# A change to a kernel

A Trainium2 kernel in Tile. Each change is traced through the code before it is run; then its result is given, and at the end why.

## The inputs

From the reference program:

~~~python
D_MODEL = 1024
BATCH = 1
SEQ = 1024
DEPTH = 1
FOURIER_GROUPS = 4
FOURIER_GROUP_DIM = 128
D_FOURIER = FOURIER_GROUPS * FOURIER_GROUP_DIM
D_CONV = D_MODEL
CONV_WIDTH = 3
N_BRANCHES = 2
D_IN_PROJ = D_FOURIER + 3 * D_CONV + N_BRANCHES * D_MODEL
N_EXPERTS = 16
EC_CAPACITY = 2
D_EXPERT = 2048
N_MOD = 6
RMS_EPS = 1e-6
kernel_name = "hybrid_fourier_shortconv_ecmoe_block"
_drawn_inputs = setup_inputs
def setup_inputs(seed: int = 0) -> dict:
    key = jax.random.key(seed)
    ks = jax.random.split(key, 20)
    f32 = jnp.float32
    nrm = lambda k, shape, scale: (jax.random.normal(k, shape, f32) * scale).astype(f32)
    D = D_MODEL
    return {
        "x": nrm(ks[0], (BATCH, SEQ, D), 1.0),
        "c": nrm(ks[1], (BATCH, D), 1.0),
        "w_ada": nrm(ks[2], (DEPTH, D, N_MOD * D), 0.5 * D ** -0.5),
        "b_ada": nrm(ks[3], (DEPTH, N_MOD * D), 0.02),
        "g_norm_mix": 1.0 + nrm(ks[4], (DEPTH, D), 0.02),
        "w_in": nrm(ks[5], (DEPTH, D, D_IN_PROJ), D ** -0.5),
        "b_gate": nrm(ks[6], (DEPTH, N_BRANCHES * D), 0.02),
        "w_fourier": nrm(ks[7], (DEPTH, D_FOURIER, D), D_FOURIER ** -0.5),
        "w_conv": nrm(ks[8], (DEPTH, CONV_WIDTH, D_CONV), CONV_WIDTH ** -0.5),
        "w_conv_out": nrm(ks[9], (DEPTH, D_CONV, D), D_CONV ** -0.5),
        "w_o": nrm(ks[10], (DEPTH, D, D), D ** -0.5),
        "g_norm_moe": 1.0 + nrm(ks[11], (DEPTH, D), 0.02),
        "w_router": nrm(ks[12], (DEPTH, D, N_EXPERTS), D ** -0.5),
        "b_router": nrm(ks[13], (DEPTH, N_EXPERTS), 0.01),
        "w_gate_e": nrm(ks[14], (DEPTH, N_EXPERTS, D, D_EXPERT), D ** -0.5),
        "w_up_e": nrm(ks[15], (DEPTH, N_EXPERTS, D, D_EXPERT), D ** -0.5),
        "w_down_e": nrm(ks[16], (DEPTH, N_EXPERTS, D_EXPERT, D), D_EXPERT ** -0.5),
        "g_final": 1.0 + nrm(ks[17], (D,), 0.02),
    }
def setup_inputs(seed=0):
    import zlib
    import numpy as np
    out = dict(_drawn_inputs(seed))
    spreads = {}
    factors = {'b_ada': 2.846,
     'g_norm_mix': 7.05,
     'b_gate': 8.0,
     'g_norm_moe': 53.294,
     'b_router': 64.0,
     'g_final': 8.56,
     'w_fourier': 3.914}
    for name, (base, spread) in spreads.items():
        noise = np.random.default_rng([zlib.crc32(name.encode()), seed]).standard_normal(out[name].shape)
        drawn = base * np.exp(spread * noise) if base else spread * noise
        out[name] = __import__('jax').numpy.asarray(drawn.astype(out[name].dtype))
    for name, factor in factors.items():
        out[name] = (out[name] * factor).astype(out[name].dtype)
    return out
~~~

## The kernel

This version passes the check below. Parts that the changes do not touch are left out, as marked.

~~~python
import numpy as np
import concourse.bass as bass
import concourse.tile as tile
from concourse import mybir
F32 = mybir.dt.float32
F32R = mybir.dt.float32r
BF16 = mybir.dt.bfloat16
I32 = mybir.dt.int32
AF = mybir.ActivationFunctionType
OP = mybir.AluOpType
AX = mybir.AxisListType
PSUM = bass.MemoryType.PSUM
P = 128
D = 1024
S = 1024
KD = D // P
ST = S // P
NE = 16
DE = 2048
EPS = 1e-6
CAP = 2 * S // NE
STEPS0 = [(32 * i, 32) for i in range(6)]
STEPS1 = [(192 + 4 * i, 4) for i in range(15)]
NJS = 192 + 60
NRA, NRB, NRC, NWO = 9, 5, 3, 6
NWS = 3
NSH = 7
FIN = ((7, 0), (7, 2), (6, 4), (2, 6))
def host_tables():
    f = {}
    p = np.arange(P)
    f["ident"] = np.eye(P)
    f["ones"] = np.ones((P, P))
    f["tri"] = (p[:, None] < p[None, :]).astype(np.float64)
    f["slot"] = np.broadcast_to(p[None, :] - 999.0, (P, P))
    f["tok"] = np.stack([np.broadcast_to(np.arange(ST)[None, :], (P, ST)),
                         np.broadcast_to(p[:, None], (P, ST))], 2).reshape(P, 2 * ST)
    f["neghalf"] = np.full((P, 2), -0.5)
    f["nmask"] = np.where(p % 64, 1.0, 0.0)[:, None]
    f["alts"] = np.stack([(-1.0) ** p, np.zeros(P)], 1)
    f["one2"] = np.broadcast_to(np.array([[1.0, 0.0]]), (P, 2))
    f["altk"] = np.broadcast_to(((-1.0) ** np.arange(512))[None, :], (P, 512))
    c = np.arange(P)[:, None]
    nrm = 1.0 / np.sqrt(1024.0 * 128.0)
    m = np.arange(66)[None, :]
    ang = 2 * np.pi * ((c * m) % 128) / 128
    f["dfte"] = np.where(m <= 64, np.cos(ang), 0.0) * nrm
    f["dfto"] = (np.sin(ang) * nrm)[:, 0:64]
    seg, col, parts = {}, 0, []
    for k, v in f.items():
        seg[k] = (col, col + v.shape[1])
        col += v.shape[1]
        parts.append(np.asarray(v, np.float32))
    s = np.arange(512)[:, None]
    k = np.arange(512)[None, :]
    ang = 2 * np.pi * ((s * k) % 1024) / 1024
    idx = np.zeros((P, 4), np.int64)
    r = np.arange(64)
    for pr in range(2):
        for h in range(2):
            g = 2 * pr + h
            idx[64 * h + r, 2 * pr] = g * 128 + r
            idx[64 * h + r, 2 * pr + 1] = g * 128 + (128 - r) % 128
    js = [np.arange(1 << b) << (30 - b * (i + 1)) for b, n in ((5, 6), (2, 15)) for i in range(n)]
    idx = np.concatenate([idx, np.broadcast_to(np.concatenate(js)[None, :], (P, NJS))], 1)
    return (seg, np.ascontiguousarray(np.concatenate(parts, 1)),
            np.cos(ang).astype(np.float32), np.sin(ang).astype(np.float32),
            np.ascontiguousarray(idx.astype(np.int32)))
SEG, TF, TCOS, TSIN, TIDX = host_tables()
class Block:
    def __init__(self, tc, io, out, dbg=None):
        self.tc = tc
        self.nc = tc.nc
        self.io = io
        self.out = out
        self.dbg = dbg or {}
    def split(self, hi, lo, src):
        self.nc.scalar.activation(hi, src, AF.Copy)
        self.nc.vector.tensor_tensor(lo, src, hi, op=OP.subtract)
    def seg(self, name):
        a, b = SEG[name]
        return self.io["tf"][:, a:b]
    def mm3(self, outs, lhs, rhs, first=True, last=True):
        nc = self.nc
        lh, ll = lhs
        for n, o in enumerate(outs):
            rh, rl = rhs[n]
            nc.tensor.matmul(o, lhsT=lh, rhs=rh, start=first, stop=False)
        for n, o in enumerate(outs):
            rh, rl = rhs[n]
            nc.tensor.matmul(o, lhsT=lh, rhs=rl, start=False, stop=False)
        for n, o in enumerate(outs):
            rh, rl = rhs[n]
            nc.tensor.matmul(o, lhsT=ll, rhs=rh, start=False, stop=last)
    def ramp(self, pool, tmp):
        nc = self.nc
        io = self.io
        b = self.B
        hf = pool.tile([P, KD, 512], F32, name="hf")
        hg = pool.tile([P, 4, 512], F32, name="hg")
        A = self.cpool.tile([P, KD], F32, name="scale")
        B = self.cpool.tile([P, KD], F32, name="shift")
        def load_x(t):
            x = tmp.tile([P, D], F32, name="x", bufs=4)
            nc.sync.dma_start(out=x, in_=io["x"][0, t * P:(t + 1) * P, :])
            return x
        def norm(x):
            sq = tmp.tile([P, D], BF16, name="sq")
            ss = pool.tile([P, 1], F32, name="ss", bufs=4)
            nc.scalar.activation(sq, x, AF.Square, accum_out=ss)
            rs = self.rstd(pool, ss, "x")
            d = pool.tile([P, P], F32, name="diag", bufs=4)
            nc.vector.tensor_scalar(d, self.ident, rs, None, op0=OP.mult)
            return x, d
        def turn(xs, k):
            ps = self.pss.tile([P, 512], F32, name="sm")
            for i, (x, d) in enumerate(xs):
                nc.tensor.matmul(ps[:, i * P:(i + 1) * P], lhsT=x[:, k * P:(k + 1) * P], rhs=d, start=True, stop=True)
            return ps
        def load_ada(h):
            ws = []
            for k in range(KD):
                w = self.ld.tile([P, 2, 512], F32, name="ld")
                nc.sync.dma_start(out=w, in_=io["w_ada"][0, k * P:(k + 1) * P, 0:2048]
                                  .rearrange("p (a h n) -> p h a n", a=2, h=2)[:, h])
                yield w
        def ada(h):
            acc = tmp.tile([P, 2, 512], F32, name="acc", bufs=2)
            for k, w in enumerate(load_ada(h)):
                if k == 0:
                    nc.vector.tensor_scalar(acc, w, self.cact[:, 0:1], None, op0=OP.mult)
                else:
                    nc.vector.scalar_tensor_tensor(acc, in0=w, scalar=self.cact[:, k:k + 1], in1=acc,
                                                   op0=OP.mult, op1=OP.add)
            return acc
        def modulation(h, acc):
            ps = self.pss.tile([P, 512], F32, name="sm")
            for a in range(2):
                for j in range(4):
                    nc.tensor.matmul(ps[:, 4 * a + j:4 * a + j + 1], lhsT=acc[:, a, j * P:(j + 1) * P],
                                     rhs=self.ones[:, 0:1], start=True, stop=True)
            hs = slice(4 * h, 4 * h + 4)
            nc.vector.tensor_tensor(B[:, hs], ps[:, 0:4], self.bada[:, hs], op=OP.add)
            nc.vector.tensor_tensor(A[:, hs], ps[:, 4:8], self.bada[:, 8 + 4 * h:12 + 4 * h], op=OP.add)
            nc.vector.scalar_tensor_tensor(A[:, hs], in0=A[:, hs], scalar=1.0, in1=self.gmix[:, hs],
                                           op0=OP.add, op1=OP.mult)
        def shape(h, k, q):
            if k % 2:
                nc.scalar.activation(h, h, AF.Identity, scale=A[:, k:k + 1], bias=B[:, k:k + 1])
                nc.scalar.activation(q[0][:, k % 4, :], h, AF.Copy)
            else:
                nc.scalar.activation(q[0][:, k % 4, :], h, AF.Identity, scale=A[:, k:k + 1], bias=B[:, k:k + 1])
                nc.vector.tensor_scalar(h, h, A[:, k:k + 1], B[:, k:k + 1], op0=OP.mult, op1=OP.add)
            nc.vector.tensor_tensor(q[1][:, k % 4, :], h, q[0][:, k % 4, :], op=OP.subtract)
        def halfprod(ps, w, q, first):
            for k in range(4):
                for i, (x, y) in enumerate(((w[0], q[0]), (w[0], q[1]), (w[1], q[0]))):
                    nc.tensor.matmul(ps, lhsT=x[:, k, :], rhs=y[:, k, :], start=first and k == 0 and i == 0,
                                     stop=not first and k == 3 and i == 2)
        def split_w(i, h, a):
            hi = self.wsp.tile([P, 4, P], F32R, name="wh")
            lo = self.wsp.tile([P, 4, P], F32R, name="wl")
            self.split(hi, lo, self.wpair[i][h][:, :, a * P:a * P + P])
            return hi, lo
# ... lines 165 to 179 left out
        pn = [[self.pab.tile([P, 512], F32, name=n) for n in ("pa", "pb", "pc")] for _ in range(2)]
# ... lines 181 to 196 left out
        for k in range(4):
            t1 = self.wsum.tile([P, 512], F32, name="s")
# ... lines 199 to 203 left out
        for k in range(4, 8):
            h22 = pool.tile([P, 512], F32, name="h22")
# ... lines 206 to 216 left out
        pn = [self.pab.tile([P, 512], F32, name=n) for n in ("pa", "pb")]
# ... lines 218 to 222 left out
    def sums(self, hf, hg):
        nc = self.nc
        b = self.B
        for k in range(4):
            t3 = hg[:, k, :]
            self.split(b["t3"][0][:, k, :], b["t3"][1][:, k, :], t3)
            nc.vector.tensor_tensor(hf[:, k, :], t3, hf[:, k, :], op=OP.add)
            self.split(b["t2"][0][:, k, :], b["t2"][1][:, k, :], hf[:, k, :])
            nc.vector.tensor_tensor(hf[:, k + 4, :], hf[:, k + 4, :], hf[:, k, :], op=OP.subtract)
            self.split(b["t4"][0][:, k, :], b["t4"][1][:, k, :], hf[:, k + 4, :])
    def load_pair(self, i, halves=(0, 1)):
        if i >= len(self.pairs):
            return
        nc = self.nc
        c0 = self.pairs[i]
        r = self.wpair.setdefault(i, {})
        for h in halves:
            if h not in r:
                r[h] = self.ld.tile([P, 4, 256], F32, name="ld")
                nc.sync.dma_start(out=r[h], in_=self.io["w_in"][0, 512 * h:512 * h + 512, c0:c0 + 256]
                                  .rearrange("(k p) n -> p k n", p=P))
    def split_pair(self, i):
        nc = self.nc
        self.load_pair(i)
        r = self.wpair.pop(i)
        r0, r1 = r[0], r[1]
        a11, a21, a12, a22 = r0[:, :, 0:P], r0[:, :, P:256], r1[:, :, 0:P], r1[:, :, P:256]
        def sp(x):
            hi = self.wsp.tile([P, 4, P], F32R, name="wh")
            lo = self.wsp.tile([P, 4, P], F32R, name="wl")
            self.split(hi, lo, x)
            return hi, lo
        def tt(x, y, op):
            o = self.wsum.tile([P, 4, P], F32, name="s")
            nc.vector.tensor_tensor(o, x, y, op=op)
            return o
# ... lines 259 to 266 left out
        yield sp(a22)
    def prod(self, o, a, b, first, last):
        nc = self.nc
        for k in range(4):
            for i, (x, y) in enumerate(((a[0], b[0]), (a[0], b[1]), (a[1], b[0]))):
                nc.tensor.matmul(o, lhsT=x[:, k, :], rhs=y[:, k, :], start=first and k == 0 and i == 0,
                                 stop=last and k == 3 and i == 2, skip_group_check=True)
    def project(self, i, c12, c21, c22):
        nc = self.nc
        w = self.split_pair(i)
        B = self.B
        pa = self.pab.tile([P, 512], F32, name="pa")
        pb = self.pab.tile([P, 512], F32, name="pb")
        pc = self.pab.tile([P, 512], F32, name="pc")
        p1 = self.p15.tile([P, 512], F32, name="p1")
        p5 = self.p15.tile([P, 512], F32, name="p5")
# ... lines 283 to 299 left out
    def fold_u(self, g, p0, p1):
        nc = self.nc
        u1 = self.p15.tile([P, 512], F32, name=("p1", "p5")[g % 2])
        nc.scalar.activation(u1, p1, AF.Copy)
        eo = self.ld.tile([P, D], F32, name="ld")
        nc.vector.tensor_copy(eo[:, 0:1], p0[:, 0:1])
        nc.vector.memset(eo[:, 512:513], 0.0)
        nc.vector.tensor_tensor(eo[:, 1:512], p0[:, 1:512], u1[:, 511:0:-1], op=OP.add)
        nc.vector.tensor_tensor(eo[:, 513:1024], p0[:, 1:512], u1[:, 511:0:-1], op=OP.subtract)
        nc.vector.tensor_copy(self.u512[:, g:g + 1], u1[:, 0:1])
        nc.gpsimd.dma_start(out=self.eo_d[g * P:(g + 1) * P, :], in_=eo)
    def ada_rest(self, pool, q):
        nc = self.nc
        io = self.io
        acc = pool.tile([P, D], F32, name="acc")
# ... lines 315 to 317 left out
        for k in range(KD):
            w = self.ld.tile([P, D], F32, name="ld")
# ... lines 320 to 323 left out
        row = pool.tile([1, D], F32, name="acc")
        for i in range(2):
            ps = self.pss.tile([P, 512], F32, name="sm")
            nc.tensor.matmul(ps[0:1, :], lhsT=self.ones[:, 0:1], rhs=acc[:, i * 512:i * 512 + 512],
                             start=True, stop=True)
            nc.scalar.activation(row[:, i * 512:(i + 1) * 512], ps[0:1, :], AF.Copy)
        nc.gpsimd.dma_start(out=self.mod_d[0:1, q * D:(q + 1) * D], in_=row)
    def conv(self, pool, n, i):
        nc = self.nc
        def pair(i, t, o=0):
            return self.project(i, t[:, 0, 512 + o:1024 + o], t[:, 1, o:512 + o], t[:, 1, 512 + o:1024 + o])
        v = pool.tile([P, 2, S], F32, name="q", bufs=2)
        pa = pair(i, v)
        nc.scalar.activation(v[:, 0, 0:512], pa, AF.Copy)
        cv = pool.tile([P, 2, S + 2], F32, name="cv")
# ... lines 339 to 344 left out
        t = pool.tile([P, 2, S], F32, name="q", bufs=2)
# ... lines 346 to 352 left out
        b = pool.tile([P, 2, S], F32, name="q", bufs=2)
# ... lines 354 to 356 left out
        nc.vector.tensor_tensor(t[:, 1, :], b[:, 1, :], t[:, 1, :], op=OP.mult)
        nc.gpsimd.dma_start(out=self.cv_d[256 * n:256 * n + 256, :].rearrange("(h p) s -> p h s", p=P), in_=t)
    def gate(self, pool, n, i):
        nc = self.nc
        t = pool.tile([P, 2, S], F32, name="q", bufs=2)
        pa = self.project(i, t[:, 0, 512:1024], t[:, 1, 0:512], t[:, 1, 512:1024])
        nc.scalar.activation(t[:, 0, 0:512], pa, AF.Sigmoid, bias=self.bgate[:, 2 * n:2 * n + 1])
        nc.scalar.activation(t[:, 0, 512:1024], t[:, 0, 512:1024], AF.Sigmoid, bias=self.bgate[:, 2 * n:2 * n + 1])
        nc.scalar.activation(t[:, 1, :], t[:, 1, :], AF.Sigmoid, bias=self.bgate[:, 2 * n + 1:2 * n + 2])
        nc.gpsimd.dma_start(out=self.sg_d[256 * n:256 * n + 256, :].rearrange("(h p) s -> p h s", p=P), in_=t)
    def fourier(self, pool, tmp):
        nc = self.nc
        io = self.io
        a, b = SEG["alts"][0], SEG["altk"][1]
        rf = tmp.tile([P, b - a], F32, name="rf")
        nc.gpsimd.dma_start(out=rf, in_=io["tf"][:, a:b])
        rr = tmp.tile([P, b - a], F32R, name="rr")
        nc.vector.tensor_copy(rr, rf)
        r = {n: rr[:, SEG[n][0] - a:SEG[n][1] - a] for n in ("alts", "one2", "altk")}
        idx = tmp.tile([P, 4], I32, name="fidx")
        nc.gpsimd.dma_start(out=idx, in_=io["ti"][:, 0:4])
        nmask = tmp.tile([P, 1], F32, name="nmask")
        nc.gpsimd.dma_start(out=nmask, in_=self.seg("nmask"))
        eos = []
        raws = {}
        def load_table(n):
            raws[n] = []
            for i in range(2):
                raw = self.ld.tile([P, 2, 512], F32, name="ld")
                nc.sync.dma_start(out=raw, in_=io[n][256 * i:256 * i + 256, :].rearrange("(k p) n -> p k n", p=P))
                raws[n].append(raw)
        for g in range(4):
            eo = self.ld.tile([P, D], F32, name="ld")
            nc.sync.dma_start(out=eo, in_=self.eo_d[g * P:(g + 1) * P, :])
            eos.append(eo)
        load_table("cos")
        vl = tmp.tile([P, 4, 96], F32, name="vl")
        rl = tmp.tile([1, 96], F32, name="rl")
# ... lines 395 to 397 left out
        def table(n):
            hi = pool.tile([P, 4, 512], F32R, name=n + "hi")
            lo = pool.tile([P, 4, 512], F32R, name=n + "lo")
            for i in range(2):
                self.split(hi[:, 2 * i:2 * i + 2, :], lo[:, 2 * i:2 * i + 2, :], raws[n][i])
            tab[n] = (hi, lo)
        pparts, qparts = [], []
        vs = {}
        def channel(g):
            pr, h = g // 2, g % 2
            if h == 0:
                vs[pr] = ([tmp.tile([P, 4, P], F32R, name="ve" + x, bufs=2) for x in "hl"],
                          [tmp.tile([P, 4, P], F32R, name="vo" + x, bufs=2) for x in "hl"],
                          [tmp.tile([1, P], F32R, name="row" + x, bufs=2) for x in "hl"])
# ... lines 412 to 414 left out
            eo = self.psm.tile([P, 2, 4, P], F32, name="mm")
# ... lines 416 to 421 left out
            rw = self.pss.tile([P, 512], F32, name="sm")
# ... lines 423 to 429 left out
        def posq(pr):
            vo = vs[pr][1]
            q = self.psm.tile([P, S], F32, name="mm")[:, 0:512]
            for st in range(4):
                self.mm3([q], (vo[0][:, st, :], vo[1][:, st, :]), [(tab["sin"][0][:, st, :], tab["sin"][1][:, st, :])],
                         first=(st == 0), last=(st == 3))
            qh = pool.tile([P, 512], F32R, name=f"q{pr}h")
            ql = pool.tile([P, 512], F32R, name=f"q{pr}l")
            self.split(qh, ql, q)
            qparts.append((qh, ql))
# ... lines 440 to 452 left out
        vlr = [tmp.tile([P, 4, 96], F32R, name="vl" + x) for x in "hl"]
        rlr = [tmp.tile([1, 96], F32R, name="rl" + x) for x in "hl"]
# ... lines 455 to 461 left out
        wp = [pool.tile([P, 2, D], F32R, name="cos" + x) for x in ("hi", "lo")]
        wm = [pool.tile([P, 2, D], F32R, name="sin" + x) for x in ("hi", "lo")]
        for pr in range(2):
            fb = []
            for i in range(2):
                x = self.ld.tile([P, D], F32, name="ld")
# ... lines 468 to 471 left out
            w = self.ld.tile([P, D], F32, name="ld")
# ... lines 473 to 476 left out
        wl = self.ld.tile([P, D], F32, name="ld")[0:96, :]
# ... lines 478 to 481 left out
        wls = pool.tile([96, D], F32R, name="wls")
# ... lines 483 to 485 left out
    def load_cv(self, k):
        t = self.ld.tile([P, S], F32, name="ld")
        self.nc.sync.dma_start(out=t, in_=self.cv_d[k * P:(k + 1) * P, :])
        self.split(self.chi[:, k, :], self.clo[:, k, :], t)
    def load_wc(self, j):
        if j >= KD or j in self.wc:
            return
        nc = self.nc
        raw = self.ld.tile([P, KD, P], F32, name="ld")
        nc.sync.dma_start(out=raw, in_=self.io["w_conv_out"][0, :, j * P:(j + 1) * P].rearrange("(k p) n -> p k n", p=P))
        hi = self.wsp.tile([P, KD, P], F32R, name="whi")
        lo = self.wsp.tile([P, KD, P], F32R, name="wlo")
        self.split(hi, lo, raw)
        self.wc[j] = (hi, lo)
    def merge(self, j):
# ... lines 501 to 505 left out
        ps = self.psm.tile([P, S], F32, name="mm")
# ... lines 507 to 511 left out
        sb = self.ld.tile([P, S], F32, name="ld")
        nc.sync.dma_start(out=sb, in_=self.sg_d[D + j * P:D + (j + 1) * P, :])
        sa = self.ld.tile([P, S], F32, name="ld")
        nc.sync.dma_start(out=sa, in_=self.sg_d[js, :])
        nc.vector.tensor_tensor(sb, ps, sb, op=OP.mult)
        pq = self.psm.tile([P, 1024], F32, name="mm")
        ny = self.pss.tile([P, 512], F32, name="sm")
# ... lines 519 to 532 left out
    def merge_out(self, pool, j, js, pq, ny, sa, sb):
        nc = self.nc
        qs = pool.tile([P, 512], F32, name="qs")
        nc.scalar.activation(qs, pq[:, 512:1024], AF.Copy)
        ya = pool.tile([P, S], F32, name="ya")
        nc.vector.tensor_tensor(ya[:, 0:512], pq[:, 0:512], qs, op=OP.subtract)
        nc.vector.tensor_copy(ya[:, 512:513], ny[:, 0:1])
        nc.vector.tensor_tensor(ya[:, 1023:512:-1], pq[:, 1:512], qs[:, 1:512], op=OP.add)
        nc.vector.tensor_tensor(ya, ya, sa, op=OP.mult)
        nc.vector.tensor_tensor(ya, ya, sb, op=OP.add)
        nc.gpsimd.dma_start(out=self.z_d[js, :], in_=ya)
        return ya
    def load_wo(self, pool, k):
        raw = pool.tile([P, D], F32, name="ld")
        self.nc.sync.dma_start(out=raw, in_=self.io["w_o"][0, k * P:(k + 1) * P, :])
        self.nc.gpsimd.tensor_tensor(raw, raw, self.gm, op=OP.mult)
        return raw
    def consts(self, pool, tmp):
        nc = self.nc
        self.ident = pool.tile([P, P], F32, name="ident")
        nc.scalar.dma_start(out=self.ident, in_=self.seg("ident"))
        self.vrow = tmp.tile([72, P], F32, name="vrow")
        io = self.io
        r = 0
        for name, n in (("c", 8), ("b_ada", 16), ("b_gate", 16), ("w_conv", 24), ("g_norm_mix", 8)):
# ... lines 558 to 560 left out
            if name == "w_conv":
                src = src[0].rearrange("w (a b) -> (w a) b", b=P)
            else:
                src = src.rearrange("o (a b) -> (o a) b", b=P)
            nc.scalar.dma_start(out=self.vrow[r:r + n, :], in_=src)
            r += n
        ps = self.pss.tile([P, 512], F32, name="sm")
        nc.tensor.transpose(ps[:, 0:72], self.vrow, self.ident[0:72, 0:72])
        self.col = pool.tile([P, 72], F32, name="col")
        nc.vector.tensor_copy(self.col, ps[:, 0:72])
        self.cact = pool.tile([P, 8], F32, name="cact")
# ... lines 572 to 574 left out
        for n in ("ones", "neghalf", "dfte", "dfto"):
            a, b = SEG[n]
            t = pool.tile([P, b - a], F32, name=n)
            nc.scalar.dma_start(out=t, in_=self.seg(n))
            setattr(self, n, t)
    def rstd(self, pool, ss, name):
        nc = self.nc
        n = ss.shape[1]
        ms = pool.tile([P, n], F32, name=name + "ms")
        nc.vector.tensor_scalar(ms, ss, 1.0 / D, EPS, op0=OP.mult, op1=OP.add)
        rs = pool.tile([P, n], F32, name=name + "rs", bufs=2)
        nc.gpsimd.tensor_tensor(rs, ms, self.neghalf[:, 0:n], op=OP.pow)
        return rs
    def posdft(self, pool, v, row, cos, r, m, nm):
        nc = self.nc
        mm = self.psm.tile([P, S], F32, name="mm")
        ps, p5 = mm[:, 0:512], mm[:, 512:1024]
        vh, vl = v
        for st in range(4):
            self.mm3([ps[0:m, :]], (vh[:, st, :], vl[:, st, :]), [(cos[0][:, st, :], cos[1][:, st, :])],
                     first=(st == 0), last=False)
        for i, x in enumerate(row):
            nc.tensor.matmul(ps[0:m, :], lhsT=x, rhs=r["altk"][0:1, :], start=False, stop=(i == 1))
# ... lines 598 to 604 left out
        if nm == "l":
            st = pool.tile([96, 514], F32R, name="lst")
# ... lines 607 to 611 left out
        hi = pool.tile([P, 514], F32R, name=nm + "h")
        lo = pool.tile([P, 514], F32R, name=nm + "l")
# ... lines 614 to 616 left out
    def mix_start(self, pool, wpool, woraw, ya, last):
        nc = self.nc
        io = self.io
        def load_z(t, k1=KD):
            ts = slice(t * P, (t + 1) * P)
            zr = self.ld.tile([P, KD, P], F32, name="ld")
            nc.sync.dma_start(out=zr[:, 0:k1, :], in_=self.z_d[0:k1 * P, ts].rearrange("(k p) s -> p k s", p=P))
            return zr
        def split_z(zr, k1=KD):
            z = [pool.tile([P, KD, P], F32R, name="z" + x, bufs=2) for x in "hl"]
            self.split(z[0][:, 0:k1, :], z[1][:, 0:k1, :], zr[:, 0:k1, :])
            return z
        def split_wo(k):
            self.split(self.wo[0][:, k, :], self.wo[1][:, k, :], woraw[k])
        self.wo = [wpool.tile([P, KD, D], F32R, name="wo" + x) for x in "hl"]
        def fill(k, ya):
            for t in range(2):
                self.split(zs[t][0][:, k, :], zs[t][1][:, k, :], ya[:, t * P:t * P + P])
# ... lines 635 to 637 left out
        for k in range(4):
            split_wo(k)
        ya = last()
        fill(KD - 1, ya)
        for k in range(4, KD):
            split_wo(k)
        self.mixo = (split_z, load_z, zs)
    def mix_out(self, pool):
        nc = self.nc
        io = self.io
        split_z, load_z, zs = self.mixo
        def turn(x2):
            xth = pool.tile([P, KD, P], F32R, name="hth")
            xtl = pool.tile([P, KD, P], F32R, name="htl")
            pt = self.psm.tile([P, KD, P], F32, name="mm")
            for hf in range(2):
                hs = slice(4 * hf, 4 * hf + 4)
                for k in range(4 * hf, 4 * hf + 4):
                    nc.tensor.transpose(pt[:, k, :], x2[:, k * P:(k + 1) * P], self.ident)
                self.split(xth[:, hs, :], xtl[:, hs, :], pt[:, hs, :])
            return xth, xtl
        def logits(t, rs, xth, xtl):
            pl = self.pss.tile([P, 512], F32, name="sm")
            for k in range(KD):
                nc.tensor.matmul(pl[:, 0:2 * NE], lhsT=xth[:, k, :], rhs=wr[:, k, :], start=(k == 0), stop=False,
                                 skip_group_check=True)
                nc.tensor.matmul(pl[:, 0:NE], lhsT=xtl[:, k, :], rhs=wr[:, k, 0:NE], start=False, stop=(k == KD - 1),
                                 skip_group_check=True)
            lg = pool.tile([P, NE], F32, name="lg", bufs=2)
            nc.vector.scalar_tensor_tensor(lg, in0=pl[:, 0:NE], scalar=rs, in1=rb, op0=OP.mult, op1=OP.add)
            nc.vector.scalar_tensor_tensor(lg, in0=pl[:, NE:2 * NE], scalar=rs, in1=lg, op0=OP.mult, op1=OP.add)
            mx = pool.tile([P, 1], F32, name="mx", bufs=2)
            nc.vector.tensor_reduce(mx, lg, axis=AX.X, op=OP.max)
            nc.vector.tensor_scalar(lg, lg, mx, None, op0=OP.subtract)
            se = pool.tile([P, 1], F32, name="se", bufs=2)
# ... lines 673 to 676 left out
        for t in range(ST):
            ts = slice(t * P, (t + 1) * P)
            zh, zl = zs.pop(0)
            x2 = self.ld.tile([P, D], F32, name="ld")
            nc.sync.dma_start(out=x2, in_=io["x"][0, ts, :])
            if t == 0:
                sf = pool.tile([P, D], F32, name="sf")
                nc.sync.dma_start(out=sf, in_=self.mod_d[0:1, 1024:2048].partition_broadcast(P))
                a2 = pool.tile([P, D], F32, name="a2")
                nc.sync.dma_start(out=a2, in_=self.mod_d[0:1, 2048:3072].partition_broadcast(P))
                gn = pool.tile([P, D], F32, name="h2")
                nc.sync.dma_start(out=gn, in_=io["g_norm_moe"].partition_broadcast(P))
                nc.vector.scalar_tensor_tensor(a2, in0=a2, scalar=1.0, in1=gn, op0=OP.add, op1=OP.mult)
            if t == 1:
                vr = pool.tile([24, P], F32, name="vr")
                nc.sync.dma_start(out=vr[0:16, :], in_=self.mod_d[:, 1024:3072].rearrange("o (a b) -> (o a) b", b=P))
                nc.sync.dma_start(out=vr[16:24, :], in_=io["g_norm_moe"].rearrange("o (a b) -> (o a) b", b=P))
                wrf = pool.tile([P, KD, NE], F32, name="wrf")
                nc.sync.dma_start(out=wrf, in_=io["w_router"][0].rearrange("(k p) e -> p k e", p=P))
                rb = pool.tile([P, NE], F32, name="rb")
                nc.sync.dma_start(out=rb, in_=io["b_router"].partition_broadcast(P))
                pv = self.pss.tile([P, 512], F32, name="sm")
                nc.tensor.transpose(pv[:, 0:24], vr, self.ident[0:24, 0:24])
                vc = pool.tile([P, 24], F32, name="vc")
# ... lines 701 to 703 left out
                wsf = pool.tile([P, KD, NE], F32, name="wsf")
                nc.vector.tensor_tensor(wsf, wrf, vc[:, 0:8, None].to_broadcast([P, KD, NE]), op=OP.mult)
                nc.vector.tensor_tensor(wrf, wrf, vc[:, 16:24, None].to_broadcast([P, KD, NE]), op=OP.mult)
                wr = pool.tile([P, KD, 2 * NE], F32R, name="wr")
                self.split(wr[:, :, 0:NE], wr[:, :, NE:], wrf)
                pv = self.pss.tile([P, 512], F32, name="sm")
                for k in range(KD):
                    nc.tensor.matmul(pv[:, 0:NE], lhsT=self.ones, rhs=wsf[:, k, :], start=(k == 0), stop=(k == KD - 1))
                nc.vector.tensor_tensor(rb, rb, pv[:, 0:NE], op=OP.add)
            if 0 < t < ST - 1:
                zs.append(split_z(load_z(t + 1)))
            ps = self.psm.tile([P, D], F32, name="mm")
            for k in range(KD):
                if k == 6 and prev is not None:
                    logits(t - 1, prev[1], *turn(prev[0]))
                self.mm3([ps[:, 0:512], ps[:, 512:1024]], (zh[:, k, :], zl[:, k, :]),
                         [(self.wo[0][:, k, n:n + 512], self.wo[1][:, k, n:n + 512]) for n in (0, 512)],
                         first=(k == 0), last=(k == KD - 1))
            h2 = pool.tile([P, D], F32, name="h2")
            ss = pool.tile([P, 2], F32, name="ss2", bufs=2)
# ... lines 724 to 728 left out
            for i in range(2):
                cs = slice(512 * i, 512 * i + 512)
                nc.scalar.activation(h2[:, cs], x2[:, cs], AF.Square, accum_out=ss[:, i:i + 1])
            eng = nc.sync if t == ST - 1 else nc.gpsimd
            self.afterld = eng.dma_start(out=self.x2_d[ts, :], in_=x2).ins
            nc.vector.tensor_tensor(ss[:, 0:1], ss[:, 0:1], ss[:, 1:2], op=OP.add)
            rs = self.rstd(pool, ss[:, 0:1], "y")
            if t == ST - 1:
                logits(t, rs, *xt)
            for i in range(2):
# ... lines 739 to 741 left out
                nc.vector.tensor_tensor(h2[:, cs], h2[:, cs], sf[:, cs], op=OP.add)
            nc.gpsimd.dma_start(out=self.h2_d[ts, :], in_=h2)
            prev = (x2, rs)
    def router_consts(self, pool):
        nc = self.nc
        self.js = pool.tile([P, NJS], I32, name="js")
        nc.sync.dma_start(out=self.js, in_=self.io["ti"][:, 4:4 + NJS])
        self.pos = pool.tile([P, ST, NE], F32, name="pos")
        self.v5 = pool.tile([P, ST, NE, 5], BF16, name="v5")
        tk = self.tok.rearrange("p (t a) -> p t a", a=2)
        nc.vector.tensor_copy(self.v5[:, :, :, 0:2], tk[:, :, None, :].to_broadcast([P, ST, NE, 2]))
    def weights3(self, pool, e0, e1):
        nc = self.nc
        res = self.prob[:, :, e0:e1]
        for i in range(3):
            dst = self.v5[:, :, e0:e1, 2 + i]
            nc.vector.tensor_copy(dst, res)
            if i < 2:
                nres = pool.tile([P, ST, e1 - e0], F32, name=f"res{i}_{e0}")
                nc.vector.tensor_tensor(nres, res, dst, op=OP.subtract)
                res = nres
    def router(self, pool, e0, e1, steps):
# ... lines 764 to 767 left out
        base = pool.tile([P, ne, 1], F32, name="base" + tg)
        nc.vector.memset(base, 0.0)
        for col, J in steps:
            cand = pool.tile([P, ne, J], I32, name="cand" + tg)
# ... lines 772 to 774 left out
            mask = pool.tile([P, ST, ne, J], BF16, name="mask" + tg)
# ... lines 776 to 778 left out
            ps = self.ptp.tile([P, 512], F32, name="tp")
# ... lines 780 to 783 left out
            ok = pool.tile([P, ne, J], F32, name="ok" + tg)
            nc.vector.scalar_tensor_tensor(ok, in0=ps[:, 0:J * ne].rearrange("p (e j) -> p e j", j=J),
                                           scalar=CAP - 0.5, in1=cf, op0=OP.is_ge, op1=OP.mult)
            base = pool.tile([P, ne, 1], F32, name="base2" + tg)
            nc.vector.tensor_reduce(base, ok, axis=AX.X, op=OP.max)
        ge = pool.tile([P, ST, 2, ne], BF16, name="ge" + tg)
        tb = base.rearrange("p e o -> p o e")
# ... lines 791 to 794 left out
        for d in (1, 2, 4):
            nx = pool.tile([P, ST, 2 * ne], BF16, name=f"ec{d}" + tg)
# ... lines 797 to 800 left out
        ps = self.ptp.tile([P, 512], F32, name="tp")
# ... lines 802 to 805 left out
        pn = self.ptp.tile([P, 512], F32, name="tp")
# ... lines 807 to 809 left out
        ng = pool.tile([P, 1, ne], F32, name="ng" + tg)
        nc.vector.tensor_scalar(ng[:, 0, :], pn[:, 0:ne], -999.0, None, op0=OP.add)
        pos = self.pos[:, :, e0:e1]
        po2 = pool.tile([P, ST, ne], F32, name="po2" + tg)
# ... lines 814 to 817 left out
        self.after = nc.vector.tensor_tensor(pos, pos, po2, op=OP.add).ins
        self.ranked = e1
    def route_rest(self, pool):
        yield from self.router(pool, 1, 2, STEPS0)
        self.weights3(pool, 1, NE)
        yield from self.router(pool, 2, NE, STEPS1)
    def pick(self, pool, e):
        nc = self.nc
        oh = pool.tile([P, ST, P], BF16, name="oh")
        nc.vector.tensor_tensor(oh, self.pos[:, :, e:e + 1].to_broadcast([P, ST, P]),
                                self.slot[:, None, :].to_broadcast([P, ST, P]), op=OP.is_equal)
        ps = self.ptp.tile([P, 512], F32, name="tp")
        for t in range(ST):
            nc.tensor.matmul(ps[:, 0:5], lhsT=oh[:, t, :], rhs=self.v5[:, t, e, :], start=(t == 0), stop=(t == ST - 1))
        idx = pool.tile([P, 1], I32, name="idx", bufs=3)
        r5 = pool.tile([P, 5], F32, name="r5", bufs=2)
        nc.vector.tensor_copy(r5, ps[:, 0:5])
        nc.vector.scalar_tensor_tensor(idx, in0=r5[:, 0:1], scalar=float(P), in1=r5[:, 1:2], op0=OP.mult, op1=OP.add)
        val = pool.tile([P, 1], F32, name="val", bufs=3)
        self.after = nc.vector.tensor_reduce(val, r5[:, 2:5], axis=AX.X, op=OP.add).ins
        xg = pool.tile([P, D], F32, name="xg")
        self.gather = nc.gpsimd.indirect_dma_start(
            out=xg, out_offset=None, in_=self.h2_d, in_offset=bass.IndirectOffsetOnAxis(ap=idx[:, 0:1], axis=0)).ins
        return idx, val, xg
    def turn(self, pool, idx, val, xg):
        nc = self.nc
        xh = pool.tile([P, KD, P], F32R, name="xh")
        xl = pool.tile([P, KD, P], F32R, name="xl")
        for hf in range(2):
            pt = self.ptp.tile([P, 4, P], F32, name="tp")
            for k in range(4):
                nc.tensor.transpose(pt[:, k, :], xg[:, (4 * hf + k) * P:(4 * hf + k + 1) * P], self.ident)
            self.split(xh[:, 4 * hf:4 * hf + 4, :], xl[:, 4 * hf:4 * hf + 4, :], pt)
        return idx, val, xh, xl
    def fetch(self, eng=None):
        eng = eng or self.nc.sync
# ... lines 854 to 858 left out
        raw = p.tile([P, 2048], F32, name="raw")
        assert name or self.scattered
        k = (r1 - r0) // P
        src = self.io[name][0, e] if name else self.x2_d
        eng.dma_start(out=raw.rearrange("p (k n) -> p k n", k=k),
                      in_=src[r0:r1, c0:c1].rearrange("(k p) n -> p k n", p=P))
        self.units.append((None if name else r0 // P, raw))
        self.nfetch += 1
    def unit(self, rows):
        row, raw = self.units.pop(0)
        while row is not None:
            self.rows.append((row, raw))
            row, raw = self.units.pop(0)
        nc = self.nc
        for i in range(2):
            hi = self.wsp.tile([P, 1024], F32R, name="whi")
            lo = self.wsp.tile([P, 1024], F32R, name="wlo")
            src = raw[:, 1024 * i:1024 * i + 1024]
            if self.npop < NWS:
                nc.scalar.activation(hi, src, AF.Copy)
                nc.gpsimd.tensor_tensor(lo, src, hi, op=OP.subtract)
            else:
                self.split(hi, lo, src)
            self.npop += 1
            if i:
                if self.npop <= NWS:
                    with self.tc.issue_after(self.gather):
                        self.fetch(nc.gpsimd)
                else:
                    self.fetch()
            yield hi.rearrange("p (k n) -> p k n", k=rows // 2), lo.rearrange("p (k n) -> p k n", k=rows // 2)
    def expert(self, pool, e, picked, side):
        nc = self.nc
        idx, val, xh, xl = picked
        last = e == NE - 1
        hs = {}
        ht = {}
        self.rows = []
        y = self.py.tile([P, D], F32, name="y")
        def up(fc, name):
            ps = self.pau.tile([P, 512], F32, name=name)
            k = 0
            for b in range(2):
                for j, (wh, wl) in enumerate(self.unit(4)):
                    if j == 0 or self.ranked < 2:
                        next(side, None)
                    for i in range(2):
                        self.mm3x(ps, (xh[:, k, :], xl[:, k, :]), (wh[:, i, :], wl[:, i, :]), k == 0, k == KD - 1)
                        k += 1
            return ps
        def put(fc):
            pt = self.ptp.tile([P, 4, P], F32, name="tp")
            h = hs.pop(fc)
            for i in range(4):
                nc.tensor.transpose(pt[:, i, :], h[:, i * P:(i + 1) * P], self.ident)
            hh = pool.tile([P, 4, P], F32R, name="hth", bufs=2)
            hl = pool.tile([P, 4, P], F32R, name="htl", bufs=2)
            self.split(hh, hl, pt)
            ht[fc] = (hh, hl)
        def down(fc, b):
            for i, (wh, wl) in enumerate(self.unit(2)):
                if i == 0:
                    next(side, None)
                f = 4 * fc + 2 * b + i
                self.mm3([y[:, 0:512], y[:, 512:1024]], [t[:, 2 * b + i, :] for t in ht[fc]],
                         [(wh[:, 0, n:n + 512], wl[:, 0, n:n + 512]) for n in (0, 512)],
                         first=(f == 0), last=(f == 15))
        if last:
            self.gl = pool.tile([P, D], F32, name="ys")
            nc.gpsimd.dma_start(out=self.gl, in_=self.io["g_final"].rearrange("(o d) -> o d", o=1)
                                .partition_broadcast(P))
        for fc in range(4):
            pa = up(fc, "a")
            if fc:
                put(fc - 1)
            pu = up(fc, "u")
            h = pool.tile([P, 512], F32, name="h", bufs=2)
            nc.scalar.activation(h, pa, AF.Silu)
            nc.vector.tensor_tensor(h, pu, h, op=OP.mult)
            hs[fc] = h
            if fc == 1:
                if last:
                    xg = pool.tile([P, D], F32, name="xg")
                    nc.gpsimd.indirect_dma_start(out=xg, out_offset=None, in_=self.x2_d,
                                                 in_offset=bass.IndirectOffsetOnAxis(ap=idx[:, 0:1], axis=0))
                else:
                    while self.ranked < e + 2:
                        next(side, None)
                    with self.tc.issue_after(self.after):
                        nxt = self.pick(pool, e + 1)
            if fc:
                down(fc - 1, 0)
                if fc == 3:
                    put(3)
                down(fc - 1, 1)
        down(3, 0)
        if not last:
            nxt = self.turn(pool, *nxt)
        if not last:
            down(3, 1)
            ys = pool.tile([P, D], F32, name="ys")
            nc.vector.scalar_tensor_tensor(ys, in0=y, scalar=val, in1=self.gf, op0=OP.mult, op1=OP.mult)
            nc.gpsimd.indirect_dma_start(out=self.x2_d, out_offset=bass.IndirectOffsetOnAxis(ap=idx[:, 0:1], axis=0),
                                         in_=ys, in_offset=None, compute_op=OP.add)
            self.scattered = e == NE - 2
            return nxt
        w = list(self.unit(2))
        ends = []
        for r in self.rows:
            ends.append(self.final(pool, *r))
            if len(ends) > 1:
                ends.pop(0)()
        ends.pop(0)()
        ss = pool.tile([P, 2], F32, name="sse")
        for n in range(2):
            cs = slice(512 * n, 512 * n + 512)
            for i, (wh, wl) in enumerate(w):
                self.mm3x(y[:, cs], [t[:, 2 + i, :] for t in ht[3]], (wh[:, 0, cs], wl[:, 0, cs]), False, i == 1)
            h = pool.tile([P, 512], F32, name="h", bufs=2)
            nc.vector.scalar_tensor_tensor(h, in0=y[:, cs], scalar=val, in1=self.gf[:, cs], op0=OP.mult, op1=OP.mult)
            nc.vector.tensor_tensor(xg[:, cs], xg[:, cs], h, op=OP.add)
            nc.scalar.activation(h, xg[:, cs], AF.Square, accum_out=ss[:, n:n + 1])
        nc.vector.tensor_tensor(ss[:, 0:1], ss[:, 0:1], ss[:, 1:2], op=OP.add)
        rs = self.rstd(pool, ss[:, 0:1], "e")
        nc.vector.scalar_tensor_tensor(xg, in0=xg, scalar=rs, in1=self.gl, op0=OP.mult, op1=OP.mult)
        nc.gpsimd.indirect_dma_start(out=self.out[0], out_offset=bass.IndirectOffsetOnAxis(ap=idx[:, 0:1], axis=0),
                                     in_=xg, in_offset=None)
    def mm3x(self, o, lhs, rhs, first, last):
        nc = self.nc
        nc.tensor.matmul(o, lhsT=lhs[0], rhs=rhs[0], start=first, stop=False)
        nc.tensor.matmul(o, lhsT=lhs[1], rhs=rhs[0], start=False, stop=False)
        nc.tensor.matmul(o, lhsT=lhs[0], rhs=rhs[1], start=False, stop=last)
    def final(self, pool, t, x):
        nc = self.nc
        x = x.rearrange("p (a d) -> p a d", a=2)
        ss = pool.tile([P, 2], F32, name="ss3", bufs=2)
        for a in range(2):
            sq = pool.tile([P, D], BF16, name="oh")
            nc.scalar.activation(sq, x[:, a, :], AF.Square, accum_out=ss[:, a:a + 1])
        rs = self.rstd(pool, ss, "f")
        nc.vector.scalar_tensor_tensor(x[:, 0, :], in0=x[:, 0, :], scalar=rs[:, 0:1], in1=self.gl,
                                       op0=OP.mult, op1=OP.mult)
        nc.scalar.activation(x[:, 1, :], x[:, 1, :], AF.Copy, scale=rs[:, 1:2])
        def end():
            nc.gpsimd.tensor_tensor(x[:, 1, :], x[:, 1, :], self.gl, op=OP.mult)
            nc.sync.dma_start(out=self.out[0, t * P:(t + 2) * P, :].rearrange("(a p) d -> p a d", p=P), in_=x)
        return end
    def run(self):
# ... lines 1007 to 1011 left out
        self.mod_d = tc.dram_tile([1, 4096], F32, name="mod_d")
        self.x2_d = tc.dram_tile([S, D], F32, name="x2_d")
        self.h2_d = tc.dram_tile([S, D], F32, name="h2_d")
        def pool(name, side="left", bufs=1, **kw):
            g = tc.tile_pool(name=name, bufs=bufs, side=side, reuse_waits="tile", **kw)
            return g, g.__enter__()
        def close(*gs):
            for g in gs:
                g.__exit__(None, None, None)
        gconst, self.cpool = pool("const")
        self.prob = self.cpool.tile([P, ST, NE], F32, name="prob")
        self.u512 = self.cpool.tile([P, 4], F32, name="u512")
        gpab, self.pab = pool("pab", bufs=2, space=PSUM)
        gpss, self.pss = pool("pss", bufs=2, space=PSUM)
        gld, self.ld = pool("ld", "right", bufs=6)
        gset, bset = pool("bset", "right")
        self.B = {n: [bset.tile([P, 4, 512], F32R, name=n + x) for x in "hl"]
                  for n in ("11", "21", "22", "t1", "t4")}
        gwsp, self.wsp = pool("wsp", bufs=6)
        gwsum, self.wsum = pool("wsum", bufs=3)
        gp15, self.p15 = pool("p15")
# ... lines 1033 to 1037 left out
        gr, r = pool("ramp")
        gr2, r2 = pool("ramp2", "right")
        self.consts(self.cpool, r2)
        hf, hg = self.ramp(r, r2)
        close(gr2)
        gset2, bset2 = pool("bset2", "right")
        for n in ("t2", "t3"):
            self.B[n] = [bset2.tile([P, 4, 512], F32R, name=n + x) for x in "hl"]
# ... lines 1046 to 1050 left out
        for n in range(8):
# ... lines 1052 to 1055 left out
            for _ in range(n % 2):
                for _ in ar:
                    pass
        close(ga, gp15, gwsum, gwsp, gset2, gset, gpss, gpab)
        gpsm, self.psm = pool("psm", bufs=3, space=PSUM)
        gpss, self.pss = pool("pss2", bufs=2, space=PSUM)
        gcv, cv = pool("cvp", "right")
        self.chi = cv.tile([P, KD, S], F32R, name="chi")
        self.clo = cv.tile([P, KD, S], F32R, name="clo")
        gfb, fb = pool("fourb", "right")
        gwsp, self.wsp = pool("wsp2", "right", bufs=2)
        gfa, fa = pool("foura")
        self.wc = {}
        self.fourier(fb, fa)
        close(gfa)
        gm, m = pool("merge")
        gor, wor = pool("worw", bufs=NWO)
        woraw = []
        for j in range(KD):
            mg = self.merge(j)
            if j == 5:
                self.gm = m.tile([P, D], F32, name="gm")
                nc.sync.dma_start(out=self.gm, in_=self.mod_d[0:1, 0:1024].partition_broadcast(P))
                woraw = [self.load_wo(wor, k) for k in range(NWO)]
            if j < KD - 1:
                ya = self.merge_out(m, j, *mg)
        close(gwsp, gfb, gcv)
        gwo, wo = pool("wo", "right")
        gmo, mo = pool("mixo", "right")
        self.ulist = []
        for e in range(NE):
            dn = [("w_down_e", e, 256 * b, 256 * b + 256, 0, D) for b in range(8)]
            for f in range(4):
# ... lines 1089 to 1093 left out
        for i, t in FIN:
            self.ulist.insert(len(self.ulist) - i, (None, NE - 1, P * t, P * t + 256, 0, D))
        self.nfetch, self.npop, self.units = 0, 0, []
        def last():
            return self.merge_out(m, KD - 1, *mg)
        self.mix_start(mo, wo, woraw, ya, last)
        close(gor, gm)
        gc, p = pool("moec")
        self.onesb = p.tile([P, P], BF16, name="onesb")
        nc.vector.memset(self.onesb, 1.0)
        self.trib = p.tile([P, P], BF16, name="trib")
        nc.gpsimd.dma_start(out=self.trib, in_=self.seg("tri"))
        for n in ("slot", "tok"):
            a, b = SEG[n]
            t = p.tile([P, b - a], F32, name=n)
            nc.sync.dma_start(out=t, in_=self.seg(n))
            setattr(self, n, t)
        self.router_consts(p)
        graw, raw = pool("rawa", bufs=NRA)
        self.mix_out(mo)
        self.ring = [raw] * NRA
        for _ in range(NRA):
            self.fetch()
        close(gmo, gwo, gld, gpss, gpsm)
        gptp, self.ptp = pool("ptp", bufs=2, space=PSUM)
        gpau, self.pau = pool("pau", bufs=2, space=PSUM)
        gpy, self.py = pool("py", space=PSUM)
        gwsp, self.wsp = pool("mwsp", "right", bufs=NWS)
        grawb, rawb = pool("rawb", "right", bufs=NRB)
        grawc, rawc = pool("rawc", "right", bufs=NRC)
        self.ring = [raw] * NRA + [rawb] * NRB + [rawc] * NRC
        with tc.issue_after(self.afterld):
            for _ in range(NRB):
                self.fetch()
        gmp, mp = pool("moe")
        self.gf = mp.tile([P, D], F32, name="gf")
        nc.sync.dma_start(out=self.gf, in_=self.mod_d[0:1, 3072:4096].partition_broadcast(P))
        for _ in self.router(mp, 0, 1, STEPS0):
            pass
        with tc.issue_after(self.after):
            self.weights3(mp, 0, 1)
            picked = self.pick(mp, 0)
        with tc.issue_after(self.gather):
            for _ in range(NRC):
                self.fetch(nc.gpsimd)
        with tc.issue_after(self.after):
            side = self.route_rest(mp)
            for _ in range(NSH):
                next(side)
        picked = self.turn(mp, *picked)
        for e in range(NE):
            picked = self.expert(mp, e, picked, side)
        close(grawc, grawb, gwsp, gmp, graw, gc, gpy, gpau, gptp, gconst)
_INS = ["x", "c", "w_ada", "b_ada", "g_norm_mix", "w_in", "b_gate", "w_fourier", "w_conv", "w_conv_out", "w_o",
        "g_norm_moe", "w_router", "b_router", "w_gate_e", "w_up_e", "w_down_e", "g_final"]
_TABLES = {"tf": TF, "cos": TCOS, "sin": TSIN, "ti": TIDX}
def kernel(**inputs):
    import concourse.bacc as bacc
    from concourse.bass_utils import run_bass_kernel_spmd
    nc = bacc.Bacc("TRN2", target_bir_lowering=False, num_devices=1)
    arrays, io = {}, {}
    for name in _INS + list(_TABLES):
        a = np.ascontiguousarray(inputs[name] if name in inputs else _TABLES[name])
        arrays[f"in_{name}_dram"] = a
        io[name] = nc.dram_tensor(f"in_{name}_dram", a.shape, mybir.dt.from_np(a.dtype), kind="ExternalInput").ap()
    out = nc.dram_tensor("out_0_dram", (1, S, D), F32, kind="ExternalOutput").ap()
# ... lines 1160 to 1164 left out
~~~

## The check

Each version is built for the chip and then run in the instruction-level simulator with its race detector on. The run must end, and the outputs must be finite and agree with the reference within bounds. A version can fail by a data race, a semaphore race, a deadlock, NaN or inf, wrong values, a read of memory that it has not written, or a refusal by the build. The simulator fills memory that was never written with NaN and refuses most reads of bytes that still belong to an earlier tile. Tile gives a tile its slot at its first write; tiles of one tag take their slots in the order in which the code first writes them, while other ready work may be reordered; a deadlock over slots is found when the kernel is built.

## Change 1, to the kernel above

~~~diff
--- before.py
+++ after.py
@@ -22,8 +22,8 @@
 STEPS0 = [(32 * i, 32) for i in range(6)]
 STEPS1 = [(192 + 4 * i, 4) for i in range(15)]
 NJS = 192 + 60
-NRA, NRB, NRC, NWO = 9, 5, 3, 6
-NWS = 3
+NRA, NRB, NRC, NWO = 8, 4, 2, 6
+NWS, NWB = 3, 6
 NSH = 7
 FIN = ((7, 0), (7, 2), (6, 4), (2, 6))
 def host_tables():
@@ -905,6 +905,8 @@
                     for i in range(2):
                         self.mm3x(ps, (xh[:, k, :], xl[:, k, :]), (wh[:, i, :], wl[:, i, :]), k == 0, k == KD - 1)
                         k += 1
+                if self.left:
+                    self.left.pop()()
             return ps
         def put(fc):
             pt = self.ptp.tile([P, 4, P], F32, name="tp")
@@ -923,7 +925,7 @@
                 self.mm3([y[:, 0:512], y[:, 512:1024]], [t[:, 2 * b + i, :] for t in ht[fc]],
                          [(wh[:, 0, n:n + 512], wl[:, 0, n:n + 512]) for n in (0, 512)],
                          first=(f == 0), last=(f == 15))
-        if last:
+        for _ in range(1 if last else 0):
             self.gl = pool.tile([P, D], F32, name="ys")
             nc.gpsimd.dma_start(out=self.gl, in_=self.io["g_final"].rearrange("(o d) -> o d", o=1)
                                 .partition_broadcast(P))
@@ -956,11 +958,14 @@
             nxt = self.turn(pool, *nxt)
         if not last:
             down(3, 1)
-            ys = pool.tile([P, D], F32, name="ys")
-            nc.vector.scalar_tensor_tensor(ys, in0=y, scalar=val, in1=self.gf, op0=OP.mult, op1=OP.mult)
-            nc.gpsimd.indirect_dma_start(out=self.x2_d, out_offset=bass.IndirectOffsetOnAxis(ap=idx[:, 0:1], axis=0),
-                                         in_=ys, in_offset=None, compute_op=OP.add)
-            self.scattered = e == NE - 2
+            def add():
+                ys = pool.tile([P, D], F32, name="ys")
+                nc.vector.scalar_tensor_tensor(ys, in0=y, scalar=val, in1=self.gf, op0=OP.mult, op1=OP.mult)
+                nc.gpsimd.indirect_dma_start(out=self.x2_d,
+                                             out_offset=bass.IndirectOffsetOnAxis(ap=idx[:, 0:1], axis=0),
+                                             in_=ys, in_offset=None, compute_op=OP.add)
+                self.scattered = e == NE - 2
+            self.left.append(add)
             return nxt
         w = list(self.unit(2))
         ends = []
@@ -1118,7 +1123,7 @@
         gptp, self.ptp = pool("ptp", bufs=2, space=PSUM)
         gpau, self.pau = pool("pau", bufs=2, space=PSUM)
         gpy, self.py = pool("py", space=PSUM)
-        gwsp, self.wsp = pool("mwsp", "right", bufs=NWS)
+        gwsp, self.wsp = pool("mwsp", "right", bufs=NWB)
         grawb, rawb = pool("rawb", "right", bufs=NRB)
         grawc, rawc = pool("rawc", "right", bufs=NRC)
         self.ring = [raw] * NRA + [rawb] * NRB + [rawc] * NRC
@@ -1141,6 +1146,7 @@
             for _ in range(NSH):
                 next(side)
         picked = self.turn(mp, *picked)
+        self.left = []
         for e in range(NE):
             picked = self.expert(mp, e, picked, side)
         close(grawc, grawb, gwsp, gmp, graw, gc, gpy, gpau, gptp, gconst)
~~~

### Trace

1. The hunks in order.
   - Constants: `NRA, NRB, NRC` go 9, 5, 3 to 8, 4, 2 (pools rawa, rawb, rawc, tag "raw"). A new `NWB = 6` appears and `NWS` stays 3.
   - `up`: after each `b` trip, `if self.left: self.left.pop()()`.
   - `expert`: `if last:` becomes `for _ in range(1 if last else 0):` around `self.gl` (tag "ys").
   - `expert`: the scale of y, the scatter-add into `x2_d` and `self.scattered` move into a closure `add`, appended to `self.left`.
   - `run`: mwsp gets `bufs=NWB`.
   - `run`: `self.left = []` is set before the expert loop.

2. Space. A "raw" tile is 2048 × 4 = 8192 bytes per partition. Three fewer give back 24576. In mwsp, "whi" and "wlo" are 1024 × 4 = 4096 bytes each, so three more of each add 6 × 4096 = 24576. The net is zero. The left side loses 8192 and the right gains 8192 in the same phase. PSUM is unchanged: ptp 2 banks, pau 4, py 2, eight in all. No growth, so no refusal follows here.

3. `NWS` as a counter. `self.npop < NWS` and `self.npop <= NWS` still compare against 3, so the first three half-units use GpSimd subtraction from SBUF, and the fetch after the first unit (npop = 2) goes through `self.nc.gpsimd`. `NWB` appears only as the bufs. The decoupling closes on those lines.

4. Does the shorter ring break the fetch order? There are 8 + 4 + 2 = 14 raw buffers, matched by the `range(NRA)`, `range(NRB)` and `range(NRC)` fetch loops. `fetch` is partly left out. An expert consumes 16 up units and 8 down units. In expert 15 the FIN insertions start from 24 entries: 24 − 7 = 17, 25 − 7 = 18, 26 − 6 = 20, 27 − 2 = 25. The `x2_d` units therefore sit at 17, 18, 20 and 25 of 28.

5. With one fetch per consumed weight unit, unit j of expert 15 brings in j + 14. Index 17 is thus fetched after unit 3, in `up(0, "u")`. The closure for expert 14 is called after unit 0, in `up(0, "a")`, and sets `self.scattered = e == NE - 2` to True. `assert name or self.scattered` is therefore satisfied. A held row buffer would first be wanted again at 17 + 14 = 31, past the last index 27. The popped rows shorten the queue by at most four of 14, so `pop(0)` finds an entry.

6. Closure values. `add` captures `idx`, `val`, `y` and `e` of its own `expert` call, so no later call rebinds them. Expert 0: `self.left` is empty and nothing runs. Expert 1: after its unit 0, `add` for expert 0 runs once; the second `b` trip finds the list empty. Experts 2 to 15 repeat this. Expert 15 appends nothing, so nothing is left over. `idx` and `val` have bufs=3; the pick for e + 2 comes at `fc == 1` of expert e + 1, after the delayed reads are written. That closes.

7. Is y overwritten before the delayed read? py has one buffer of two banks. `y = self.py.tile(...)` is called at the start of expert e + 1, but the slot goes to y at its first write, in `down(0, 0)` under `fc == 1`. The delayed `scalar_tensor_tensor(ys, in0=y, ...)` of expert e precedes that in code, in `up(0, "a")`. So y(e + 1) waits on the reader of y(e), which is a legal order as long as that reader can run. For experts 1 to 14 this holds. Its operands are legal: one PSUM tensor, one SBUF tensor and a `[P, 1]` scalar on VectorE.

8. Does that reader always get its output slot? `ys = pool.tile([P, D], F32, name="ys")` is in `mp`, opened by `pool("moe")` with bufs=1, and has no bufs of its own, so the tag "ys" has one slot. Experts 0 to 12: ys(e) is written in expert e + 1 and released by its scatter-add, then ys(e + 1) takes the slot. No conflict.

9. Expert 15, same tag. `for _ in range(1 if last else 0):` runs its body once, before the `for fc` loop. It executes `self.gl = pool.tile([P, D], F32, name="ys")` and the DMA that writes it. That is the first write of a "ys" tile in expert 15, after ys(13) has been released. Only later, inside `up(0, "a")`, does the closure of expert 14 create ys(14) under the same tag and write it. The code order is ys(13), gl, ys(14). Before the change ys(14) was written at the end of expert 14, ahead of gl.

10. When does gl release the slot? Its readers are `final` (`in1=self.gl`, then `end()` with `self.gl`) and the closing `scalar_tensor_tensor(xg, in0=xg, scalar=rs, in1=self.gl, ...)`. That last one depends on xg, which adds `h`, computed from y(15) after all its down matmuls. Can y(15) be written? Its first write in `down(0, 0)` needs the single py slot, still held by y(14). The only outstanding reader of y(14) is the delayed `scalar_tensor_tensor` into ys(14), which needs the "ys" slot held by gl.

11. The cycle is: ys(14) waits for gl's release; gl's last reader waits for y(15); y(15) waits for y(14)'s release; that release waits for the write of ys(14). Could reordering undo it? Tiles of one tag are first written in code order, so ys(14) cannot pass gl. A second loop exists as well: `final` works on rows read from `x2_d` after the scatter-add whose source is ys(14), and gl cannot be released before `final` has read it. Changing `if` to a one-trip `for` alters nothing.

12. Remaining places. The gather `xg` from `x2_d` in expert 15 comes at `fc == 1`, after the scatter is written. Wider mwsp only lets splits run further ahead. Neither adds an earlier failure.

13. Weighing: space, fetch order and closure captures hold. The order gl before ys(14) in a one-slot tag forms a slot cycle on every schedule. The forecast is a deadlock, found while the kernel is being built, before any value is computed.

Verdict before the run: it deadlocks (chance of passing: 3 in 100).

### Result

The version deadlocked.

~~~text
DeadlockException: Deadlock detected!
Tile ys_15984 (needed by I-15985, InstTensorScalarPtr from kernel.py::963) is waiting for a slot of tag 'ys' (without tag= or offset=, a tile's tag is its name) of pool 'moe' (bufs=1); all of that tag's slots are held by ys_15959.
Tile y_15958 (needed by I-16169, InstMatmult from kernel.py::88) is waiting for a slot of tag 'y' (without tag= or offset=, a tile's tag is its name) of pool 'py' (bufs=1); all of that tag's slots are held by y_15331.
Tile whi_16331 (needed by I-16333, InstActivation from kernel.py::78) is waiting for a slot of tag 'whi' (without tag= or offset=, a tile's tag is its name) of pool 'mwsp' (bufs=6); all of that tag's slots are held by whi_16165, whi_16175, whi_16187, whi_16197, whi_16311, whi_16321.
Tile hth_16397 (needed by I-16399, InstActivation from kernel.py::78) is waiting for a slot of tag 'hth' (without tag= or offset=, a tile's tag is its name) of pool 'moe' (bufs=2); all of that tag's slots are held by hth_16109, hth_16259.
If the tiles on a line above must be live at the same time, raise bufs= for their tag or give some of them another tag.
  line 1166, in kernel: with tile.TileContext(nc) as tc:
~~~

## Trying a fix

Steps 9 to 11 found it: `ys_15959` is `self.gl`, `ys_15984` the delayed expert 14 product at line 963, and `y_15958` waits behind `y_15331`. The `whi` and `hth` lines follow. `self.gl` must be written after that closure, without undoing the delay.

~~~diff
--- before.py
+++ after.py
@@ -926,8 +926,4 @@
                          [(wh[:, 0, n:n + 512], wl[:, 0, n:n + 512]) for n in (0, 512)],
                          first=(f == 0), last=(f == 15))
-        for _ in range(1 if last else 0):
-            self.gl = pool.tile([P, D], F32, name="ys")
-            nc.gpsimd.dma_start(out=self.gl, in_=self.io["g_final"].rearrange("(o d) -> o d", o=1)
-                                .partition_broadcast(P))
         for fc in range(4):
             pa = up(fc, "a")
@@ -941,4 +937,7 @@
             if fc == 1:
                 if last:
+                    self.gl = pool.tile([P, D], F32, name="ys")
+                    nc.gpsimd.dma_start(out=self.gl, in_=self.io["g_final"].rearrange("(o d) -> o d", o=1)
+                                        .partition_broadcast(P))
                     xg = pool.tile([P, D], F32, name="xg")
                     nc.gpsimd.indirect_dma_start(out=xg, out_offset=None, in_=self.x2_d,
~~~

At `fc == 1` the closure of expert 14 is already written, so the order becomes ys(13), ys(14), gl. The slot passes to gl after the scatter-add, which needs nothing from y(15), and every reader of gl comes after the loop. No bytes are added. The remaining risk is a fault hidden behind the deadlock, such as the 14 raw buffers holding four row tiles; steps 4 and 5 count that as safe. Chance of passing: 91 in 100.

The patched version passed the check.

The run confirms that with `self.gl` written at `fc == 1` the version builds and passes; it was not run on a chip. It does not test the shorter raw rings or the wider mwsp alone. The patch cures the fault and keeps the deferral. It gives up the early issue of the `g_final` load. The move is not the only cure, although the try says that `self.gl` must be written after the closure: a second slot for the tag, or a tag of its own for `self.gl`, as the message offers, would also break the chain, for 4096 bytes more per partition; neither was run. Any place behind the first `up(fc, "a")` and ahead of `final` would give the same tag order.

## Why change 1 failed

Tiles of one tag are first written in code order, as the check states, and Tile keeps a slot until every access to its tile is done; so a tile written early in a one-slot tag must not have an access that depends on a later tile of that tag. Before the change, the product of expert 14 was written at the end of its own `expert` call, ahead of `self.gl`, and that order protected these lines.

On a chip. The build stops while the instructions are being ordered, so no program exists and nothing reaches a chip.

The trace in hindsight. Steps 9 to 11 decided it and hold. The message confirms the ys and y links of that chain; the whi and hth waits were not forecast. Recounted: 3 × 8192 = 24576 freed and 6 × 4096 = 24576 added in step 2; row units at 17, 18, 20 and 25 of 28 in step 4. Step 5, with its 31, rests on the partly left-out `fetch`. The deadlock alone does not settle that doubt, but the patched version, with the same ring and deferral, passed the check.

To carry over. When work that first writes a tile is deferred past other code, list every tile of its tag in the new code order, and check that each can get a slot without waiting for an access that depends, directly or through other slots, on that tile's own first write. With one slot, no access to an earlier tile may depend on a later one.
